# A change to a kernel

A Trainium2 kernel in Tile. Each change is traced through the code before it is run; then its result is given, and at the end why.

## The inputs

From the reference program:

~~~python
D_MODEL = 1024
BATCH = 1
SEQ = 128
DEPTH = 1
DEC_BATCH = 1
DEC_SEQ = 1024
PAST_LEN = 128
GRID_W = 64
MIX_WIDTH = D_MODEL
LRU_WIDTH = MIX_WIDTH // 2
LRU_BLOCKS = 8
LRU_BLOCK_W = LRU_WIDTH // LRU_BLOCKS
LRU_CONV_WIDTH = 4
LRU_CONV_PAD_LEFT = 2
LRU_C = 8.0
RET_WIDTH = MIX_WIDTH - LRU_WIDTH
RET_HEADS = 4
RET_HEAD_DIM = RET_WIDTH // RET_HEADS
RET_CHUNK = 128
IN_WIDTH = 2 * LRU_WIDTH + 4 * RET_WIDTH
FFN_HIDDEN = ((8 * D_MODEL // 3 + 127) // 128) * 128
FFN_CONV_WIDTH = 3
N_MOD = 6
EPS = 1e-6
kernel_name = 'hymba_rglru_retention_convffn_dit_step'
~~~

The reference program's inputs, by name, type and shape:

~~~text
x_prompt: float32 [1, 128, 1024]
x_sample: float32 [1, 1024, 1024]
state_lru_fw: float32 [1, 1, 512]
state_lru_bw: float32 [1, 1, 512]
state_ret_fw: float32 [1, 1, 4, 128, 128]
state_ret_bw: float32 [1, 1, 4, 128, 128]
c: float32 [1, 1024]
c_ctx: float32 [1024]
norm1_w: float32 [1, 1024]
w_mod: float32 [1, 1024, 6144]
b_mod: float32 [1, 6144]
w_in: float32 [1, 1024, 3072]
lru_conv_w: float32 [1, 4, 512]
lru_conv_b: float32 [1, 512]
lru_wa_fw: float32 [1, 8, 64, 64]
lru_ba_fw: float32 [1, 512]
lru_wx_fw: float32 [1, 8, 64, 64]
lru_bx_fw: float32 [1, 512]
lru_lambda_fw: float32 [1, 512]
lru_wa_bw: float32 [1, 8, 64, 64]
lru_ba_bw: float32 [1, 512]
lru_wx_bw: float32 [1, 8, 64, 64]
lru_bx_bw: float32 [1, 512]
lru_lambda_bw: float32 [1, 512]
ret_decay_fw: float32 [1, 4]
ret_decay_bw: float32 [1, 4]
ret_gn_w: float32 [1, 512]
w_out: float32 [1, 1024, 1024]
norm2_w: float32 [1, 1024]
ffn_w_gate: float32 [1, 1024, 2816]
ffn_w_up: float32 [1, 1024, 2816]
ffn_conv_w: float32 [1, 3, 3, 2816]
ffn_conv_b: float32 [1, 2816]
ffn_w_down: float32 [1, 2816, 1024]
final_norm_w: float32 [1024]
~~~

## The kernel

This version passes the check below.

~~~python
import numpy as np
import concourse.bass as bass
import concourse.tile as tile
from concourse import mybir
F32 = mybir.dt.float32
F32R = mybir.dt.float32r
BF16 = mybir.dt.bfloat16
AF = mybir.ActivationFunctionType
ALU = mybir.AluOpType
MUL, ADD, SUB = ALU.mult, ALU.add, ALU.subtract
D = 1024
T = 1152
NB = 3
BW = 384
NT = 9
KD = 8
LW = 512
FH = 2816
NF = 22
EPS = 1e-6
U = T
P_N1, P_N2, P_CW, P_CB, P_GB, P_LAM, P_H0, P_GN = 0, 8, 16, 32, 36, 52, 385, 68
P_BM, P_FW, P_FB, P_NE, P_DL, P_C, P_BG = 72, 104, 302, 324, 352, 353, 369
NP = 393
SEQ = ('c1 m0 p0 x0 h0 m1 x1 h1 m2 x2 w1 c0 m3 x3 m4 x4 w2 m5 x5 l0 m6 x6 w3 p1 m7 x7 | '
       'y0 s0 t1 y1 s1 t2 l1 y2 s2 t3 y3 s3 t4 y4 s4 t5 y5 s5 t6 y6 s6 t7 y7 s7 t8 t0')
WARM, NU, CD = 4, 14, 1
PIN0 = True
PIN1 = False
PINH = True
PINS = False
G0 = 0
ND = (0, 6)
CPIN = ()
M0 = 9
FB = (6, 0, 1)
EXTRA = ((4, 'l', 0), (20, 'g', 0))
PA, PB = (), ()
PINL = True
PRE = (10, 500, 100)
PM = [(m, k) for m in (1, 2, 3) for k in range(0, 8, 2)]
TORD = (1, 2, 3, 0, 4, 5, 6, 7, 8)
ORDER = ("R0 L0 R0 L0 R0 R0 R0 L0 L0 R1 L1 R1 R0 L1 R1 L1 R1 R1 R1 L2 "
         "R2 L1 R2 L2 R2 R3 L2 R2 R2 R2 R3 R3 L3 R3 R3 R3 L2 L3 L3 L3")
FIRST = (0, 12, 16, 8)
class Rot:
    def __init__(self, views):
        self.v, self.i = views, -1
    def __call__(self):
        self.i += 1
        return self.v[self.i % len(self.v)]
def body(tc, I, O):
    nc = tc.nc
    V, S, G, PE, Q = nc.vector, nc.scalar, nc.gpsimd, nc.tensor, nc.sync
    from contextlib import ExitStack
    ctx = ExitStack()
    with ctx:
        cp_ = ctx.enter_context(tc.tile_pool(name="cst", bufs=1))
        wp = ctx.enter_context(tc.tile_pool(name="wp", bufs=1))
        hp = ctx.enter_context(tc.tile_pool(name="hp", bufs=16))
        pp = ctx.enter_context(tc.tile_pool(name="pp", bufs=1, space=bass.MemoryType.PSUM))
        dp = ctx.enter_context(tc.tile_pool(name="dp", bufs=1, space=bass.MemoryType.DRAM))
        ps = pp.tile([128, 8, 512], F32, name="ps")
        ysc = dp.tile([NT, KD, 128, 128], F32, name="ysc")
        x2sc = dp.tile([NT, 128, D], F32, name="x2sc")
        rvec = dp.tile([2, 4, 128], F32, name="rvec")
        tvec = dp.tile([4, 256], F32, name="tvec")
        mrow = dp.tile([2, 2, D], F32, name="mrow")
        def new(n):
            uid[0] += 1
            return cp_.tile([128, n], F32, name="c%d" % uid[0])
        uid = [0]
        ident, par = new(128), new(NP)
        Ac1, Bc1, Ac2, Bc2 = (new(16) for _ in range(4))
        rcol, ecol = new(28), new(28)
        negsp, halfsp = new(8), new(8)
        stat, mh = new(32), new(8)
        nlru, b1c, gcol, mc = new(8), new(16), new(16), new(56)
        def wr():
            return wp.tile([128, 1024], F32, name="wr", tag="wr", bufs=4)
        def wh():
            return wp.tile([128, 1024], F32R, name="wh", tag="wh", bufs=3)
        def wl():
            return wp.tile([128, 1024], F32R, name="wl", tag="wl", bufs=3)
        def wg():
            return wp.tile([128, 1024], F32, name="wg", tag="g", bufs=2)
        def wt():
            return wp.tile([128, 1024], F32, name="wt", tag="wt", bufs=2)
        def ht_(n=U, dt=F32R, name="h"):
            return hp.tile([128, n], dt, name=name, tag="h")
        pj = tc.tile_pool(name="pj", bufs=1)
        pq = pj.__enter__()
        def u_(name, n=U, dt=F32):
            return pq.tile([128, n], dt, name=name, tag="u", bufs=NU)
        def t_(name, n, bufs):
            return pq.tile([128, n], F32, name=name, tag=name, bufs=bufs)
        def pc(o, n=1):
            return par[:, o:o + n]
        hh = [ht_(U + 2, name="hh") for _ in range(KD)]
        hl = [ht_(U + 2, name="hl") for _ in range(KD)]
        def b3(v):
            return v.rearrange("p (b n) -> p b n", b=NB)
        def psg(b0):
            return ps[:, b0:b0 + NB, 0:BW]
        gb = Rot([0, 3])
        sbk = Rot([6, 7])
        def mm(out, l, r, start, stop):
            PE.matmul(out, l, r, start=start, stop=stop, skip_group_check=True)
        after, last_load = None, [None]
        def prep(src, n=1024, new=None):
            with tc.high_priority(offset=PREP):
                raw, h, l = (a()[:, :n] for a in new or (wr, wh, wl))
                with tc.issue_after(after) if after else ExitStack():
                    last_load[0] = Q.dma_start(raw, src)
                S.activation(h, raw, AF.Copy)
                G.tensor_tensor(l, raw, h.bitcast(F32), SUB)
            return h, l
        def cols(b, shift):
            return slice(b * BW, (b + 1) * BW) if not shift else slice(0 if b == 0 else 2 + b * BW, 2 + (b + 1) * BW)
        def gemm_T(b0, w, xh, xl, shift=False):
            h, l = (a.rearrange("p (k m) -> p k m", m=128) for a in w)
            nk = len(xh)
            for k in range(nk):
                for i, (a, x) in enumerate(((h, xh), (h, xl), (l, xh))):
                    for b in range(NB):
                        o = slice(2 if shift and b else 0, BW + 2 if shift else BW)
                        mm(ps[:, b0 + b, o], a[:, k, :], x[k][:, cols(b, shift)],
                           k == 0 and i == 0, k == nk - 1 and i == 2)
        def mj():
            return pq.tile([128, D], BF16, name="mj")
        def order():
            return tc.issue_after(after) if after else ExitStack()
        def crow_load(c):
            with order():
                ld = Q.dma_start(crow[c], I["crow"][:, c * D:(c + 1) * D].to_broadcast([128, D]))
            S.activation(crow[c], crow[c], AF.Silu)
            return ld
        xs, xb, msc, msh = {}, {}, {}, {}
        def x_load(k):
            xs[k] = u_("xs")[:, BW:]
            with order():
                return Q.dma_start(xs[k], I["xt"][k, :, BW:])
        def y_load(k):
            xb[k] = t_(*YT[k])
            with order():
                return Q.dma_start(xb[k], I["xt"][k, :, :BW])
        def mod_load(k):
            msc[k] = wg() if k % 2 else wr()
            with order():
                return Q.dma_start(msc[k], I["wm"][0, k])
        def shift_load(k):
            msh[k] = wr()
            with order():
                return Q.dma_start(msh[k], I["wms"][k])
        def tok_load(t):
            raw = wg()
            with order():
                ld = Q.dma_start(raw, I["x"][t * 128:(t + 1) * 128])
            S.activation(raw, raw, AF.Square, accum_out=stat[:, t:t + 1])
            return ld
        def par_load(i):
            with order():
                return Q.dma_start(ident, I["ident"]) if i else Q.dma_start(par, I["par"])
        YT = [(n, BW, c) for n, c in (("kb", 2), ("qf", 1), ("qb", 1), ("am", 1), ("kb", 2), ("qf", 1), ("qb", 1), ("am", 1))]
        crow = [wt() for c in range(2)]
        ones = t_("so", 128, 1)
        V.memset(ones, 1.0)
        zero = t_("msk", BW, 1)
        V.memset(zero, 0.0)
        for _ in range(WARM):
            mm(ps[:, 0, :BW], zero[:, 0:128], zero, True, True)
        S.activation(mh, zero[:, 0:8], AF.Silu)
        V.memset(ecol, float(np.e))
        V.memset(mh, -0.5)
        PREP = 0
        wf, wf0, wx = [], [], []
        def wf_load(p, v=slice(0, D)):
            if v.start == 0:
                wf0.append(u_("wraw")[:, :D])
            with order():
                return Q.dma_start(wf0[p][:, v], I["wfirst"][p, :, v])
        def half_load(i):
            return wf_load(0, slice(i * 512, (i + 1) * 512))
        def wf_prep(k):
            p, v = k // 2, slice(k % 2 * 512, (k % 2 + 1) * 512)
            if k % 2 == 0:
                wf.append((wh(), wl()) if p < 3 else (u_("wf", D, F32R), u_("wf", D, F32R)))
            h, l = (a[:, v] for a in wf[p])
            S.activation(h, wf0[p][:, v], AF.Copy)
            tc.keep_in_program_order(V.tensor_tensor(l, wf0[p][:, v], h.bitcast(F32), SUB))
        def wl_load(i):
            raw = wr()
            wx.append(raw)
            with order():
                return Q.dma_start(raw, I["win"][EXTRA[i][0]])
        def wx_prep(i):
            h, l = u_("wf", D, F32R), u_("wf", D, F32R)
            wf.append((h, l))
            S.activation(h, wx[i], AF.Copy)
            tc.keep_in_program_order(V.tensor_tensor(l, wx[i], h.bitcast(F32), SUB))
        def loads(seq):
            nonlocal after
            for a in seq.split():
                ld = {"w": wf_load, "m": mod_load, "s": shift_load, "x": x_load, "y": y_load, "c": crow_load,
                      "p": par_load, "l": wl_load, "h": half_load, "t": tok_load}[a[0]](int(a[1])) or last_load[0]
                after = ld.ins
        seq = SEQ.split("|")
        loads(seq[0])
        def decays():
            sm = t_("sf", 128, 2)
            lamdec = pc(P_LAM, 16)
            na, y, s, s2, p = (sm[:, 16 * i:16 * i + 16] for i in range(1, 6))
            tc.keep_in_program_order(V.tensor_scalar(na, lamdec, -1.0, None, MUL))
            V.tensor_tensor(na, na, lamdec, ALU.min)
            G.tensor_tensor(y, ecol[:, 0:16], na, ALU.pow)
            V.tensor_scalar(s, y, 2.0, None, ADD)
            V.reciprocal(s, s)
            V.tensor_tensor(s, s, y, MUL)
            V.tensor_tensor(s2, s, s, MUL)
            V.tensor_scalar(p, s2, 1.0 / 15.0, None, MUL)
            for n in (13, 11, 9, 7, 5, 3):
                V.scalar_tensor_tensor(p, p, 1.0 / n, s2, ADD, MUL)
            V.scalar_tensor_tensor(p, p, 1.0, s, ADD, MUL)
            V.tensor_scalar(na, lamdec, -1.0, 0.0, MUL, ALU.max)
            V.scalar_tensor_tensor(p, p, 2.0, na, MUL, ADD)
            V.tensor_scalar(negsp, p[:, 0:8], -8.0, None, MUL)
            V.tensor_scalar(halfsp, p[:, 0:8], 4.0, None, MUL)
            ne = pc(P_NE, 28).rearrange("p (i h) -> p i h", h=4)
            rc = rcol.rearrange("p (i h) -> p i h", h=4)
            V.scalar_tensor_tensor(rc[:, 0:3], ne[:, 0:3], -1.0, p[:, None, 8:12].to_broadcast([128, 3, 4]), MUL, MUL)
            V.scalar_tensor_tensor(rc[:, 3:7], ne[:, 3:7], -1.0, p[:, None, 12:16].to_broadcast([128, 4, 4]), MUL, MUL)
            tc.keep_in_program_order(G.tensor_tensor(rcol, ecol, rcol, ALU.pow))
        def cond(v, k):
            return v.rearrange("p (c k) -> p c k", c=2)[:, :, k]
        def mod_dot(dst, k, raw, rows, junk, pin=False, cs=(1, 0), pool=()):
            for c in cs:
                if c in pool:
                    G.tensor_tensor(raw, raw, rows[c], MUL)
                    S.activation(raw, raw, AF.Copy, accum_out=dst[:, 8 * c + k:8 * c + k + 1])
                    continue
                i = V.scalar_tensor_tensor(junk if c == 1 else raw, raw, 1.0, rows[c], MUL, MUL,
                                           accum_out=dst[:, 8 * c + k:8 * c + k + 1])
                if pin and c == cs[0]:
                    tc.keep_in_program_order(i)
        S.activation(b1c[:, 0:8], pc(P_BM, 8), AF.Identity, bias=ones[:, 0:1])
        S.activation(b1c[:, 8:16], pc(P_BM + 24, 8), AF.Identity, bias=ones[:, 0:1])
        nb = t_("gsc", 8, 2)
        G.tensor_tensor(nb, b1c[:, 0:8], pc(P_N1, 8), MUL)
        SS = u_("ss")
        def scale(k, c, pin=False):
            mod_dot(Ac1, k, msc[k], crow, mj(), pin, cs=(c,), pool=(0,) if k in PA else ())
            a = Ac1[:, 8 * c + k:8 * c + k + 1]
            S.activation(a, a, AF.Identity, bias=nb[:, k:k + 1], scale=pc(P_N1 + k))
        def shift(k):
            mod_dot(Bc1, k, msh[k], crow, mj(), pool=(0,) if k in PB else ())
            sh, bm = cond(Bc1, k), pc(P_BM + 8 + k)
            S.activation(hh[k][:, 0:2], sh, AF.Identity, bias=bm)
            V.scalar_tensor_tensor(hl[k][:, 0:2], sh, bm, hh[k][:, 0:2].bitcast(F32), ADD, SUB)
        def modulate(k, c, src, lo, hi, pin=False):
            sc = Ac1[:, 8 * c + k:8 * c + k + 1]
            h = hh[k][:, 2 + lo:2 + hi]
            S.activation(h, src, AF.Copy, scale=sc)
            i = V.scalar_tensor_tensor(hl[k][:, 2 + lo:2 + hi], src, sc, h.bitcast(F32), MUL, SUB)
            if pin:
                tc.keep_in_program_order(i)
        def norm(blks, b):
            n = len(blks)
            t0, nt = 3 * blks[0], 3 * n
            ss, rs = stat[:, t0:t0 + nt], stat[:, 16 + t0:16 + t0 + nt]
            V.tensor_scalar(ss, ss, 1.0 / D, EPS, MUL, ADD)
            G.tensor_tensor(rs, ss, mh[:, 0:1].to_broadcast([128, nt]), ALU.pow)
            r = SS[:, t0 * 128:(t0 + nt) * 128]
            V.tensor_tensor(r.rearrange("p (t i) -> p t i", i=128), ident[:, None, :].to_broadcast([128, nt, 128]),
                            rs[:, :, None].to_broadcast([128, nt, 128]), MUL)
            for i, blk in enumerate(blks):
                mm(ps[:, b + i, 0:BW], ones, SS[:, blk * BW:(blk + 1) * BW], True, True)
            S.activation(r.rearrange("p (b n) -> p b n", b=n), ps[:, b:b + n, 0:BW], AF.Copy)
        def m_const(i, kind, c, src):
            d = mc[:, 2 * i:2 * i + 2]
            S.activation(d, src, AF.Copy, scale=128.0 ** -0.5 if kind == "k" else 1.0)
            if kind != "x":
                return [d]
            e = mc[:, 48 + 2 * c:50 + 2 * c]
            V.tensor_scalar(e, d, pc(P_CW + 8 + c), pc(P_CB + c), MUL, ADD)
            return [e, d]
        def m_func(kind, c):
            f = {"l": AF.Gelu_apprx_tanh, "g": AF.Silu}.get(kind, AF.Identity)
            sc = 128.0 ** -0.5 if kind == "k" else 1.0
            return ((f, pc(P_CW + 8 + c)), (f, 1.0)) if kind == "x" else ((f, sc),)
        def m_finish(kind, c, dst, cs, pin=False):
            for e, (d, (f, sc)) in enumerate(zip(dst, m_func(kind, c))):
                for n, v in enumerate((slice(0, 128), slice(128, T))):
                    i = S.activation(d[:, v], dst[-1][:, v], f, bias=cs[e][:, n:n + 1], scale=sc)
                    if pin:
                        tc.keep_in_program_order(i)
        def w_first(j, k):
            if j >= 4:
                return [v[:, k * 128:(k + 1) * 128] for v in wf[j]]
            return [v.rearrange("p (k j m) -> p k j m", k=2, j=4)[:, k % 2, j] for v in wf[k // 2]]
        def part(k, js, blks, bank, by_tile):
            prod = [(j, i, w, x) for j in js for i, (w, x) in enumerate(zip((0, 0, 1), (hh, hl, hh)))]
            prod = [p + (blk,) for p in (prod if by_tile else sorted(prod, key=lambda q: q[1])) for blk in blks]
            for j, i, w, x, blk in sorted(prod, key=lambda q: (q[1], q[4])) if k == 0 and len(blks) == 2 else prod:
                mm(ps[:, bank(j, blk), 2 if blk else 0:BW + 2], w_first(j, k)[w], x[k][:, cols(blk, True)],
                   k == 0 and i == 0, k == KD - 1 and i == 2)
        def sample(k):
            for lo, hi in ((BW, 2 * BW), (2 * BW, T)) if k == 0 else ((BW, T),):
                modulate(k, 1, xs[k][:, lo - BW:hi - BW], lo, hi, PINH)
        def block0(k):
            modulate(k, 0, xb[k][:, 0:128], 0, 128)
            modulate(k, 1, xb[k][:, 128:], 128, BW)
            shift(k)
        early, raws = {}, []
        wf_prep(0)
        scale(0, 1, True)
        for k in range(KD):
            if k < KD - 1:
                scale(k + 1, 1, True)
            sample(k)
            if k < KD - 1:
                wf_prep(k + 1)
            if k >= CD:
                scale(k - CD, 0, True)
            part(k, range(4), (1, 2), lambda j, blk: 2 * j + blk - 1, k == KD - 1)
        wx_prep(0)
        loads(seq[1])
        for k in range(KD - CD, KD):
            scale(k, 0)
        for j, kind in enumerate("xkvq"):
            early[FIRST[j]] = [u_(kind + "0") for _ in range(2 if kind == "x" else 1)]
        FK = tuple(zip(FIRST, "xkvq", (0,) * 4)) + EXTRA
        def raw_out(i, b):
            S.activation(early[i][-1][:, BW:].rearrange("p (b n) -> p b n", b=2), ps[:, b:b + 2, 2:BW + 2], AF.Copy)
        for j in range(4):
            raw_out(FIRST[j], 2 * j)
        for n, (i, kind, c) in enumerate(EXTRA):
            for k in range(KD):
                part(k, (4 + n,), (1, 2), lambda j, blk: 2 * n + blk - 1, False)
                if k % 2:
                    block0(4 * n + k // 2)
                if (n, k) == (0, 3):
                    wx_prep(1)
                if (n, k) == ND:
                    decays()
            early[i] = [u_("e")]
            raw_out(i, 2 * n)
        B0 = (4, 5, 6, 7, 0, 1)
        for k in range(KD):
            part(k, range(6), (0,), lambda j, blk: B0[j], k == KD - 1)
            if k == 5:
                norm((1, 2), 2)
                norm((0,), 2)
        def complete(j):
            i, kind, c = FK[j]
            b = B0[j]
            dst = early[i]
            cs = m_const(i, kind, c, ps[:, b, 0:2])
            V.tensor_tensor(dst[-1][:, :BW], ps[:, b, 2:BW + 2], SS[:, :BW], MUL)
            V.tensor_tensor(dst[-1][:, BW:], dst[-1][:, BW:], SS[:, BW:], MUL)
            if i in FIRST:
                m_finish(kind, c, dst, cs)
            else:
                late[i] = (kind, c, dst, cs)
        late = {}
        for j in range(6):
            complete(j)
        for _ in range(G0):
            gb()
        vec = t_("sf", 128, 2)[:, 0:16]
        V.tensor_scalar(vec[:, 0:4], rcol[:, 4:8], pc(P_DL), None, ADD)
        V.tensor_copy(vec[:, 4:8], rcol[:, 12:16])
        V.tensor_copy(vec[:, 8:12], rcol[:, 0:4])
        V.tensor_copy(vec[:, 12:16], rcol[:, 16:20])
        b = sbk()
        PE.transpose(ps[0:16, b, 0:128], vec, ident)
        vrow = t_("so", 128, 1)
        V.tensor_copy(vrow[0:16, :], ps[0:16, b, 0:128])
        for i in range(2):
            Q.dma_start(tvec[:, i * 128:(i + 1) * 128], vrow[4 * i:4 * i + 4, :])
            Q.dma_start(rvec[i], vrow[8 + 4 * i:12 + 4 * i, :])
        def mtile(i, kind, c):
            if i in early:
                if i in late:
                    m_finish(*late[i], pin=PINL)
                return early[i]
            dst = [u_(kind) for _ in range(2 if kind == "x" else 1)]
            w = prep(I["win"][i])
            g = gb()
            gemm_T(g, w, hh, hl, True)
            cs = m_const(i, kind, c, ps[:, g, 0:2])
            V.tensor_tensor(b3(dst[-1]), ps[:, g:g + NB, 2:BW + 2], b3(SS), MUL)
            m_finish(kind, c, dst, cs)
            return dst
        def mod_bg(m, k, dst, rows, junk, raw, pin=False):
            with tc.issue_after(after) if after and m < 4 else ExitStack():
                Q.dma_start(raw, I["wm"][m, k])
            mod_dot(dst, k, raw, rows, junk, pin, pool=(0,) if (m, k) in PM else ())
        def mod_gate(g, grow):
            for c in range(2):
                v = gcol[:, 8 * c:8 * c + 8]
                V.tensor_tensor(v, v, pc(P_BG + 8 * g, 8), ADD)
            b = sbk()
            PE.transpose(ps[0:16, b, 0:128], gcol, ident)
            S.activation(grow[0:16, 0:128], ps[0:16, b, 0:128], AF.Copy)
            Q.dma_start(mrow[g].rearrange("c (k n) -> (c k) n", n=128), grow[0:16, 0:128])
        todo = [(m, k) for m in (1, 2, 3) for k in range(KD)]
        def mod_step():
            if not todo:
                return
            m, k = todo.pop(0)
            with tc.high_priority(offset=PREP):
                mod_bg(m, k, (Bc2, Ac2, gcol)[m - 1], crow, mj(), wg(), True)
            if m == 1:
                V.tensor_scalar(cond(Bc2, k), cond(Bc2, k), pc(P_BM + 16 + k), None, ADD)
            elif m == 2:
                V.tensor_scalar(cond(Ac2, k), cond(Ac2, k), b1c[:, 8 + k:9 + k], pc(P_N2 + k), ADD, MUL)
        def lru(c):
            wgt = prep(I["wgate"][c], 512)
            xc, lx = mtile(c, "x", c)
            cw = [pc(P_CW + 4 * j + c) for j in range(4)]
            for j in (0, 1, 3):
                for lo, hi in ((0, 128), (128, T)):
                    s, e = (lo + 2 - j, hi) if j < 2 else (lo, hi - 1)
                    V.scalar_tensor_tensor(xc[:, s:e], lx[:, s + j - 2:e + j - 2], cw[j], xc[:, s:e], MUL, ADD)
            xh, xl = u_("xh", dt=F32R), u_("xl", dt=F32R)
            S.activation(xh, xc, AF.Copy)
            V.tensor_tensor(xl, xc, xh.bitcast(F32), SUB)
            yield
            gw = [a.rearrange("p (g m) -> p g m", m=128) for a in wgt]
            def gate(i, dst):
                g = gb()
                gemm_T(g, (gw[0][:, i, :], gw[1][:, i, :]), [xh], [xl])
                S.activation(b3(dst), psg(g), AF.Sigmoid, bias=pc(P_GB + 4 * i + c))
            bufs = []
            for d in range(2):
                bufs.append((u_("P"), u_("Q")))
                gate(2 * d, bufs[d][0])
                gate(2 * d + 1, bufs[d][1])
            yield
            for d in range(2):
                P, Qq = bufs[d]
                Tt = u_("T")
                ns, hs = negsp[:, 4 * d + c:4 * d + c + 1], halfsp[:, 4 * d + c:4 * d + c + 1]
                h0 = pc(P_H0 + 4 * d + c)
                S.activation(Tt, P, AF.Tanh, scale=hs)
                S.activation(P, P, AF.Exp, scale=ns)
                V.tensor_tensor(Qq, Qq, xc, MUL)
                V.scalar_tensor_tensor(Tt, P, 1.0, Tt, ADD, MUL)
                V.scalar_tensor_tensor(P, Tt, 2.0, Tt, SUB, MUL)
                S.activation(P, P, AF.Sqrt, scale=-1.0)
                V.tensor_scalar(Tt, Tt, -1.0, 1.0, MUL, ADD)
                V.tensor_tensor(Qq, Qq, P, MUL)
                if d == 0:
                    V.tensor_tensor_scan(P[:, 0:128], Tt[:, 0:128], Qq[:, 0:128], 0.0, MUL, ADD)
                    V.tensor_tensor_scan(P[:, 128:], Tt[:, 128:], Qq[:, 128:], h0, MUL, ADD)
                    V.tensor_copy(nlru[:, c:c + 1], P[:, 0:1])
                else:
                    V.tensor_tensor_scan(P[:, 0:128][:, ::-1], Tt[:, 0:128][:, ::-1], Qq[:, 0:128][:, ::-1],
                                         0.0, MUL, ADD)
                    V.tensor_tensor_scan(P[:, 128:][:, ::-1], Tt[:, 128:][:, ::-1], Qq[:, 128:][:, ::-1],
                                         h0, MUL, ADD)
                    V.tensor_copy(nlru[:, 4 + c:5 + c], P[:, 127:128])
            Pf, Pb = bufs[0][0], bufs[1][0]
            V.tensor_tensor(Pf, Pf, Pb, ADD)
            yield
            gl, = mtile(4 + c, "l", c)
            V.tensor_tensor(Pf, Pf, gl, MUL)
            Q.dma_start(ysc[:, 2 * c].rearrange("t p i -> p t i"), Pf.rearrange("p (t i) -> p t i", i=128))
            yield
        def ret(h):
            RK, = mtile(12 + h, "k", h)
            yield
            RV, = mtile(16 + h, "v", h)
            yield
            RVN, RSB, RSF = (u_(n) for n in ("rvn", "rsb", "rsf"))
            msk = t_("msk", BW, 1)
            tv = tvec[h:h + 1, :]
            Q.dma_start(msk[:, 0:128], bass.AP(tensor=tv.tensor, offset=tv.offset, ap=[[1, 128], [1, 128]]))
            for i in range(2):
                Q.dma_start(msk[:, 128 * (i + 1):128 * (i + 2)], rvec[i, h:h + 1].to_broadcast([128, 128]))
            mT, hf, hb = (msk[:, i * 128:(i + 1) * 128] for i in range(3))
            bc = lambda a: a[:, None, :].to_broadcast([128, 3, 128])
            tf, tb = rcol[:, 4 + h:5 + h], rcol[:, 20 + h:21 + h]
            gf, gbk = rcol[:, 8 + h:9 + h], rcol[:, 24 + h:25 + h]
            SB, SF = (v[:, 0:1024].rearrange("p (c e) -> p c e", e=128) for v in (RSB, RSF))
            Q.dma_start(SB[:, 7], I["sret"][1, h])
            Q.dma_start(SF[:, 0], I["sret"][0, h])
            tl = lambda v, t: v[:, t * 128:(t + 1) * 128]
            for blk in (2, 1, 0):
                b = sbk()
                for i in range(3):
                    PE.transpose(ps[:, b, i * 128:(i + 1) * 128], tl(RK, 3 * blk + i), ident)
                kb, kf = t_("kb", BW, 2), t_("qf", BW, 1)
                S.activation(kb, ps[:, b, 0:BW], AF.Copy, scale=tb)
                S.activation(kf, ps[:, b, 0:BW], AF.Copy, scale=tf)
                b = sbk()
                for i in range(3):
                    PE.transpose(ps[:, b, i * 128:(i + 1) * 128], tl(RV, 3 * blk + i), ident)
                S.activation(RVN[:, blk * BW:(blk + 1) * BW], ps[:, b, 0:BW], AF.Copy)
                ts = range(3 * blk, min(3 * blk + 3, 8))
                bb, bf = sbk(), sbk()
                for i in range(3):
                    if 3 * blk + i != 1:
                        mm(ps[:, bb, i * 128:(i + 1) * 128], tl(kb, i), tl(RVN, 3 * blk + i), True, True)
                for t in ts:
                    mm(ps[:, bf, t % 3 * 128:t % 3 * 128 + 128], tl(kf, t % 3), tl(RVN, t), True, True)
                for i in (2, 1, 0):
                    c = 3 * blk + i - 1
                    kv = ps[:, bb, i * 128:(i + 1) * 128]
                    if c > 0:
                        V.scalar_tensor_tensor(SB[:, c - 1], SB[:, c], gbk, kv, MUL, ADD)
                    elif c < 0:
                        so = t_("so", 128, 1)
                        V.tensor_copy(so, kv)
                        Q.dma_start(O["nret_bw"][h], so)
                lo = max(ts[0], 1)
                S.activation(SF[:, lo:ts[-1] + 1], ps[:, bf, lo % 3 * 128:(ts[-1] % 3 + 1) * 128].rearrange(
                    "p (c e) -> p c e", e=128), AF.Copy)
                if blk == 0:
                    so = t_("so", 128, 1)
                    S.activation(so, ps[:, bf, 0:128], AF.Copy)
                    Q.dma_start(O["nret_fw"][h], so)
            for c in range(7):
                V.scalar_tensor_tensor(SF[:, c + 1], SF[:, c], gf, SF[:, c + 1], MUL, ADD)
            yield
            RQ, = mtile(8 + h, "q", h)
            yield
            RG, = mtile(20 + h, "g", h)
            yield
            for blk in range(3):
                b = sbk()
                for i in range(3):
                    t = 3 * blk + i
                    mm(ps[:, b, i * 128:(i + 1) * 128], tl(RK, t), tl(RQ, t), True, True)
                am, qf, qb = t_("am", BW, 1), t_("qf", BW, 1), t_("qb", BW, 1)
                r3 = lambda v: v.rearrange("p (c n) -> p c n", n=128)
                V.tensor_tensor(r3(am), r3(ps[:, b, 0:BW]), bc(mT[:, ::-1]), MUL)
                qs = RQ[:, blk * BW:(blk + 1) * BW]
                V.tensor_tensor(r3(qf), r3(qs), bc(hf), MUL)
                V.tensor_tensor(r3(qb), r3(qs), bc(hb), MUL)
                bo = sbk()
                for i in range(3):
                    t = 3 * blk + i
                    c = t - 1
                    o = ps[:, bo, i * 128:(i + 1) * 128]
                    mm(o, tl(am, i), tl(RVN, t), True, c < 0)
                    if c >= 0:
                        mm(o, tl(qb, i), SB[:, c], False, False)
                        mm(o, tl(qf, i), SF[:, c], False, True)
                on = t_("kb", BW, 2)
                bnst, bnag, gsc = t_("bnst", 18, 2), t_("bnag", 6, 2), t_("gsc", 8, 2)
                ag = bnag.rearrange("p (c n) -> p c n", n=2)
                for i in range(3):
                    st = bnst[:, 6 * i:6 * i + 6]
                    V.bn_stats(st, ps[:, bo, i * 128:(i + 1) * 128])
                    V.bn_aggr(bnag[:, 2 * i:2 * i + 2], st)
                var, rstd = gsc[:, 0:3], gsc[:, 3:6]
                V.tensor_scalar(var, ag[:, :, 1], EPS, None, ADD)
                G.tensor_tensor(rstd, var, mh[:, 0:3], ALU.pow)
                for i in range(3):
                    V.tensor_scalar(tl(on, i), ps[:, bo, i * 128:(i + 1) * 128], bnag[:, 2 * i:2 * i + 1],
                                    rstd[:, i:i + 1], SUB, MUL)
                b = sbk()
                for i in range(3):
                    PE.transpose(ps[:, b, i * 128:(i + 1) * 128], tl(on, i), ident)
                sl = slice(blk * BW, (blk + 1) * BW)
                V.scalar_tensor_tensor(RG[:, sl], ps[:, b, 0:BW], pc(P_GN + h), RG[:, sl], MUL, MUL)
                Q.dma_start(ysc[3 * blk:3 * blk + 3, 2 * h + 1].rearrange("t p i -> p t i"),
                            RG[:, sl].rearrange("p (t i) -> p t i", i=128))
            yield
        gens = {"LR"[i] + str(c): f(c) for c in range(4) for i, f in enumerate((lru, ret))}
        for i, g in enumerate(ORDER.split()):
            PREP = PRE[1] if i >= PRE[0] else PRE[2]
            next(gens[g])
            if i >= M0:
                mod_step()
        assert not todo
        Q.dma_start(O["nlru"], nlru)
        mod_gate(0, t_("so", 128, 1))
        g1 = [wg(), wg()]
        pj.__exit__(None, None, None)
        fp = ctx.enter_context(tc.tile_pool(name="fp", bufs=1))
        h2 = [fp.tile([128, KD, U], F32R, name="h2%d" % i) for i in range(2)]
        h2h, h2l = ([v[:, k, :] for k in range(KD)] for v in h2)
        woh = [ht_(D, name="woh") for _ in range(KD)]
        wol = [ht_(D, name="wol") for _ in range(KD)]
        Y = {}
        def y_load(t, part):
            if part == 0:
                Y[t] = (wh(), wl())
            y, (h, l) = wr(), Y[t]
            sl = slice(0, 768) if part == 0 else slice(768, 1024)
            ks = slice(0, 6) if part == 0 else slice(6, 8)
            Q.dma_start(y[:, sl].rearrange("p (k i) -> p k i", i=128), ysc[t, ks].rearrange("k p i -> p k i"))
            S.activation(h[:, sl], y[:, sl], AF.Copy)
            V.tensor_tensor(l[:, sl], y[:, sl], h[:, sl].bitcast(F32), SUB)
        def wo_prep(k):
            raw = wr()
            Q.dma_start(raw, I["wout"][k])
            S.activation(woh[k], raw, AF.Copy)
            G.tensor_tensor(wol[k], raw, woh[k].bitcast(F32), SUB)
        def nat(pair, xh, xl, w_h, w_l, first, last, hs=(0, 1)):
            for h in hs:
                for i, (a, w) in enumerate(((xh, w_h), (xh, w_l), (xl, w_h))):
                    mm(ps[:, pair + h, :], a, w[:, h * 512:(h + 1) * 512], first and i == 0, last and i == 2)
        def y_mm(t, k, pair):
            h, l = Y[t]
            sl = slice(k * 128, (k + 1) * 128)
            nat(pair, h[:, sl], l[:, sl], woh[k], wol[k], k == 0, k == KD - 1)
        def post(t, pair):
            xv = wr()
            Q.dma_start(xv, I["x"][t * 128:(t + 1) * 128])
            tm = wt()
            c = 0 if t == 0 else 1
            V.tensor_tensor(tm.rearrange("p (h n) -> p h n", h=2), ps[:, pair:pair + 2, :],
                            g1[c].rearrange("p (h n) -> p h n", h=2), MUL)
            V.tensor_tensor(xv, xv, tm, ADD)
            Q.dma_start(x2sc[t], xv)
            ss, rs = stat[:, t:t + 1], stat[:, 16 + t:17 + t]
            S.activation(tm, xv, AF.Square, accum_out=ss)
            V.tensor_scalar(ss, ss, 1.0 / D, EPS, MUL, ADD)
            G.tensor_tensor(rs, ss, mh[:, 0:1], ALU.pow)
            V.tensor_scalar(tm, xv, rs, None, MUL)
            ht = fp.tile([128, KD, 128], F32, name="ht", tag="ht")
            for q in range(2):
                b = sbk()
                for i in range(4):
                    k = 4 * q + i
                    PE.transpose(ps[:, b, i * 128:(i + 1) * 128], tm[:, k * 128:(k + 1) * 128], ident)
                for i in range(4):
                    k = 4 * q + i
                    S.activation(ht[:, k], ps[:, b, i * 128:(i + 1) * 128], AF.Identity,
                                 bias=Bc2[:, 8 * c + k:8 * c + k + 1], scale=Ac2[:, 8 * c + k:8 * c + k + 1])
            w = [v[:, :, t * 128:(t + 1) * 128] for v in h2]
            V.tensor_copy(w[0], ht)
            V.tensor_tensor(w[1], ht, w[0].bitcast(F32), SUB)
        pr = Rot([0, 2, 4])
        for c in range(2):
            Q.dma_start(g1[c], mrow[0, c:c + 1].to_broadcast([128, D]))
        pairs = {}
        for t in range(3):
            pairs[t] = pr()
            y_load(t, 0)
        for k in range(6):
            wo_prep(k)
            for t in range(3):
                y_mm(t, k, pairs[t])
        wo_prep(6)
        wo_prep(7)
        for t in range(3):
            y_load(t, 1)
            for k in (6, 7):
                y_mm(t, k, pairs[t])
            post(t, pairs[t])
        y_load(3, 0)
        for t in range(3, NT):
            p_ = pr()
            if t + 1 < NT:
                y_load(t + 1, 0)
            y_load(t, 1)
            for k in range(KD):
                y_mm(t, k, p_)
            post(t, p_)
        acc = [ht_(D, F32, "acc") for t in range(NT)]
        A = [(ht_(name="ah"), ht_(name="al")) for _ in range(2)]
        gr, cvs = ht_(dt=F32, name="gr"), [ht_(dt=F32, name="cva") for _ in range(2)]
        rs3 = lambda v: v[:, 128:].rearrange("p (r c) -> p r c", c=64)
        def ffn_gate(n):
            cva = cvs[n % 2]
            w = prep(I["wffn"][n, 0])
            g = 0
            gemm_T(g, w, h2h, h2l)
            S.activation(b3(cva), psg(g), AF.Identity, bias=pc(P_FB + n), scale=pc(P_FW + 9 * n + 4))
            S.activation(b3(gr), psg(g), AF.Copy)
            gs, cs = rs3(gr), rs3(cva)
            for j in range(9):
                dr, dc = j // 3 - 1, j % 3 - 1
                if dr == 0 and dc == 0:
                    continue
                wt = pc(P_FW + 9 * n + j)
                rl, rh, cl, ch = max(0, -dr), 16 - max(0, dr), max(0, -dc), 64 - max(0, dc)
                o = cs[:, rl:rh, cl:ch]
                i = V.scalar_tensor_tensor(o, gs[:, rl + dr:rh + dr, cl + dc:ch + dc], wt, o, MUL, ADD)
                if n in CPIN and j == 0:
                    tc.keep_in_program_order(i)
                if dr == 0:
                    o = cva[:, max(0, -dc):128 - max(0, dc)]
                    V.scalar_tensor_tensor(o, gr[:, max(0, dc):128 - max(0, -dc)], wt, o, MUL, ADD)
            S.activation(cva, cva, AF.Gelu_apprx_tanh)
        def ffn_up(n):
            cva = cvs[n % 2]
            w = prep(I["wffn"][n, 1])
            g = 3
            gemm_T(g, w, h2h, h2l)
            with tc.high_priority(offset=150):
                V.tensor_tensor(b3(cva), b3(cva), psg(g), MUL)
            ah, al = A[n % 2] if n < NF - 1 else (h2h[0], h2l[0])
            S.activation(ah, cva, AF.Copy)
            V.tensor_tensor(al, cva, ah.bitcast(F32), SUB)
            return ah, al
        pf = Rot([6, 3, 0, 6, 3, 6, 0, 6, 0])
        AA = {}
        def down_mm(t, pair, n, w, first, last, hs=(0, 1)):
            ah, al = AA[n]
            sl = slice(t * 128, (t + 1) * 128)
            nat(pair, ah[:, sl], al[:, sl], w[0], w[1], first, last, hs)
        def hv(v):
            return v.rearrange("p (h n) -> p h n", h=2)
        def ffn_down(n):
            w = prep(I["wdown"][n])
            for t in range(NT):
                pair = pf()
                down_mm(t, pair, n, w, True, True)
                if n == 0:
                    V.tensor_copy(hv(acc[t]), ps[:, pair:pair + 2, :])
                else:
                    with tc.high_priority(offset=150):
                        V.tensor_tensor(hv(acc[t]), hv(acc[t]), ps[:, pair:pair + 2, :], ADD)
        ffn_gate(0)
        AA[0] = ffn_up(0)
        ffn_gate(1)
        ffn_down(0)
        ffn_gate(2)
        AA[1] = ffn_up(1)
        for n in range(2, NF):
            if n + 1 < NF:
                ffn_gate(n + 1)
            if n < NF - 2:
                ffn_down(n - 1)
            AA[n] = ffn_up(n)
            if n == 2:
                crow = [wt() for c in range(2)]
                for c in range(2):
                    crow_load(c)
            if 3 <= n < 11:
                mod_bg(4, n - 3, gcol, crow, fp.tile([128, D], BF16, name="mj2", tag="ht"), wr())
            if n == 11:
                mod_gate(1, wt())
                g2 = [wg(), wg()]
                for c in range(2):
                    Q.dma_start(g2[c], mrow[1, c:c + 1].to_broadcast([128, D]))
        fnw = wt()
        Q.dma_start(fnw, I["fnw"].to_broadcast([128, D]))
        def last_prep(n, h, l, fold):
            raw = wr()
            Q.dma_start(raw, I["wdown"][n])
            if fold:
                V.tensor_tensor(raw, raw, g2[1], MUL)
            S.activation(h, raw, AF.Copy)
            (G if fold else V).tensor_tensor(l, raw, h.bitcast(F32), SUB)
            return h, l
        def x2_add(t):
            x2 = wr()
            Q.dma_start(x2, x2sc[t])
            G.tensor_tensor(acc[t], acc[t], g2[0 if t == 0 else 1], MUL)
            G.tensor_tensor(acc[t], acc[t], x2, ADD)
        def out_tile(t, w, more=None):
            pair = pf()
            halves = 1 if t < NT - 1 else 2
            ss, rs = stat[:, t:t + 1], stat[:, 16 + t:17 + t]
            part = stat[:, 30:32]
            for h in range(halves):
                for i in range(3):
                    down_mm(t, pair, NF - 3 + i, w[i], i == 0, i == 2, (0, 1) if halves == 1 else (h,))
                sl = slice(0, D) if halves == 1 else slice(h * 512, (h + 1) * 512)
                p = ps[:, pair:pair + 2, :] if halves == 1 else ps[:, pair + h:pair + h + 1, :]
                v = lambda a: a[:, sl].rearrange("p (h n) -> p h n", n=512)
                with tc.high_priority(offset=150):
                    if t == 0:
                        tm = wr()
                        V.tensor_tensor(v(tm), p, v(g2[0]), MUL)
                        V.tensor_tensor(acc[t], acc[t], tm, ADD)
                    else:
                        V.tensor_tensor(v(acc[t]), v(acc[t]), p, ADD)
                S.activation(cvs[0][:, sl], acc[t][:, sl], AF.Square, scale=1.0 / 32,
                             accum_out=ss if halves == 1 else part[:, h:h + 1])
                if halves > 1 and h == 0:
                    G.tensor_tensor(cvs[1][:, sl], acc[t][:, sl], fnw[:, sl], MUL)
            if halves > 1:
                with tc.high_priority(offset=150):
                    V.scalar_tensor_tensor(ss, part[:, 0:1], EPS, part[:, 1:2], ADD, ADD)
                    G.tensor_tensor(rs, ss, mh[:, 0:1], ALU.pow)
            else:
                V.tensor_scalar(ss, ss, EPS, None, ADD)
                G.tensor_tensor(rs, ss, mh[:, 0:1], ALU.pow)
            dst = O["yp"] if t == 0 else O["ys"][(t - 1) * 128:t * 128]
            if halves > 1:
                S.activation(acc[t][:, 0:512], cvs[1][:, 0:512], AF.Copy, scale=rs)
            def finish(h, n, pin=False):
                sl = slice(h * n, (h + 1) * n)
                if halves == 1 or h:
                    i = V.scalar_tensor_tensor(acc[t][:, sl], acc[t][:, sl], rs, fnw[:, sl], MUL, MUL)
                    if pin:
                        tc.keep_in_program_order(i)
                Q.dma_start(dst[:, sl], acc[t][:, sl])
            if t == TORD[-2]:
                finish(0, 512)
                return lambda: finish(1, 512, True)
            if more:
                more()
            for h in range(halves):
                finish(h, D // halves)
        last = [last_prep(n, wh(), wl(), True) for n in range(NF - 3, NF)]
        tiles = TORD
        for t in tiles[:4]:
            x2_add(t)
        last0 = [last_prep(NF - 3 + i, h2h[1 + i][:, :D], h2l[1 + i][:, :D], False) for i in range(3)]
        for t in tiles[4:]:
            x2_add(t)
        more = None
        for t in tiles:
            more = out_tile(t, last if t else last0, more)
_OUTS = {"yp": (128, D), "ys": (1024, D), "nlru": (128, 8), "nret_fw": (4, 128, 128), "nret_bw": (4, 128, 128)}
def _pack(inputs):
    f = {k: np.asarray(v, dtype=np.asarray(v).dtype) for k, v in inputs.items()}
    col = lambda a, n: np.asarray(a).reshape(n, 128).T
    d = {}
    d["x"] = np.concatenate([f["x_prompt"][0], f["x_sample"][0]], 0)
    d["xt"] = d["x"].T.reshape(8, 128, T)
    par = np.zeros((128, NP), np.float32)
    def put(o, a):
        par[:, o:o + a.shape[1]] = a
    put(P_N1, col(f["norm1_w"][0], 8))
    put(P_N2, col(f["norm2_w"][0], 8))
    put(P_CW, col(f["lru_conv_w"][0], 16))
    put(P_CB, col(f["lru_conv_b"][0], 4))
    for i, n in enumerate(("lru_ba_fw", "lru_bx_fw", "lru_ba_bw", "lru_bx_bw")):
        put(P_GB + 4 * i, col(f[n][0], 4))
    for i, s in enumerate(("fw", "bw")):
        put(P_LAM + 4 * i, col(f["lru_lambda_" + s][0], 4))
        put(P_H0 + 4 * i, col(f["state_lru_" + s][0, 0], 4))
    put(P_LAM + 8, np.repeat(np.concatenate([f["ret_decay_fw"], f["ret_decay_bw"]], 1), 128, axis=0))
    put(P_GN, col(f["ret_gn_w"][0], 4))
    bm = f["b_mod"][0].reshape(6, D)
    for i, m in enumerate((1, 0, 3, 4)):
        put(P_BM + 8 * i, col(bm[m], 8))
    put(P_FW, f["ffn_conv_w"][0].reshape(9, NF, 128).transpose(2, 1, 0).reshape(128, 9 * NF))
    put(P_FB, col(f["ffn_conv_b"][0], NF))
    p = np.arange(128, dtype=np.float32)
    ne = np.stack([p + 1, 127 - p, 0 * p + 128, p + 1, 128 - p, p, 0 * p + 128], 1)
    put(P_NE, np.repeat(ne, 4, axis=1))
    par[127, P_DL] = 1.0
    for i, m in enumerate((2, 5)):
        put(P_BG + 8 * i, col(bm[m], 8))
    put(P_C, np.stack([col(f["c_ctx"], 8), col(f["c"][0], 8)], 2).reshape(128, 16))
    d["par"] = par
    d["ident"] = np.eye(128, dtype=np.float32)
    wm = f["w_mod"][0].reshape(D, 6, 8, 128).transpose(1, 2, 3, 0)
    d["wm"] = wm[[1, 3, 4, 2, 5]]
    d["wms"] = wm[0]
    d["crow"] = np.concatenate([f["c_ctx"], f["c"][0]]).reshape(1, 2 * D)
    d["win"] = f["w_in"][0].reshape(8, 128, 24, 128).transpose(2, 1, 0, 3).reshape(24, 128, 1024)
    d["wfirst"] = d["win"][list(FIRST)].reshape(4, 128, 4, 2, 128).transpose(2, 1, 3, 0, 4).reshape(4, 128, 1024)
    wg = np.zeros((4, 128, 4, 128), np.float32)
    for i, n in enumerate(("lru_wa_fw", "lru_wx_fw", "lru_wa_bw", "lru_wx_bw")):
        for b in range(8):
            s = 64 * (b % 2)
            wg[b // 2, s:s + 64, i, s:s + 64] = f[n][0, b]
    d["wgate"] = wg.reshape(4, 128, 512)
    d["sret"] = np.stack([f["state_ret_fw"][0, 0], f["state_ret_bw"][0, 0]])
    d["wout"] = f["w_out"][0].reshape(2, 4, 128, D).transpose(1, 0, 2, 3).reshape(8, 128, D)
    g, u = (f[n][0].reshape(8, 128, NF, 128).transpose(2, 1, 0, 3).reshape(NF, 128, 1024)
            for n in ("ffn_w_gate", "ffn_w_up"))
    d["wffn"] = np.stack([g, u], 1)
    d["wdown"] = f["ffn_w_down"][0].reshape(NF, 128, D)
    d["fnw"] = f["final_norm_w"].reshape(1, D)
    return {k: np.ascontiguousarray(v) for k, v in d.items()}
def kernel(**inputs):
    import concourse.bacc as bacc
    from concourse.bass_utils import run_bass_kernel_spmd
    arrays = _pack(inputs)
    nc = bacc.Bacc("TRN2", target_bir_lowering=False, num_devices=1)
    I = {n: nc.dram_tensor("in_" + n, a.shape, mybir.dt.from_np(a.dtype), kind="ExternalInput").ap()
         for n, a in arrays.items()}
    O = {n: nc.dram_tensor("out_" + n, s, F32, kind="ExternalOutput").ap() for n, s in _OUTS.items()}
    with tile.TileContext(nc, schedule_with_timeline_sim=True) as tc:
        body(tc, I, O)
    r = run_bass_kernel_spmd(nc, [{"in_" + n: a for n, a in arrays.items()}], core_ids=[0]).results[0]
    o = {n: np.asarray(r["out_" + n]) for n in _OUTS}
    nl = o["nlru"].reshape(128, 2, 4).transpose(1, 2, 0).reshape(2, 1, 1, LW)
    return (o["yp"][None], o["ys"][None], np.ascontiguousarray(nl[0]), np.ascontiguousarray(nl[1]),
            o["nret_fw"][None, None], o["nret_bw"][None, None])
~~~

## The check

Each version is built for the chip and then run in the instruction-level simulator with its race detector on. The run must end, and the outputs must be finite and agree with the reference within bounds. A version can fail by a data race, a semaphore race, a deadlock, NaN or inf, wrong values, a read of memory that it has not written, or a refusal by the build. The simulator fills memory that was never written with NaN and refuses most reads of bytes that still belong to an earlier tile. Tile gives a tile its slot at its first write; tiles of one tag take their slots in the order in which the code first writes them, while other ready work may be reordered; a deadlock over slots is found when the kernel is built.

## Change 1, to the kernel above

~~~diff
--- before.py
+++ after.py
@@ -40,7 +40,7 @@
 PRE = (10, 500, 100)
 PM = [(m, k) for m in (1, 2, 3) for k in range(0, 8, 2)]
 TORD = (1, 2, 3, 0, 4, 5, 6, 7, 8)
-ORDER = ("R0 L0 R0 L0 R0 R0 R0 L0 L0 R1 L1 R1 R0 L1 R1 L1 R1 R1 R1 L2 "
+ORDER = ("L1 R0 L0 R0 L0 R0 R0 R0 L0 L0 R1 R1 R1 R0 L1 L1 R1 R1 R1 L2 "
          "R2 L1 R2 L2 R2 R3 L2 R2 R2 R2 R3 R3 L3 R3 R3 R3 L2 L3 L3 L3")
 FIRST = (0, 12, 16, 8)
 class Rot:
~~~

### Trace

1. One hunk, in `ORDER`. `L1`, formerly at index 10, moves to index 0, so the new head is `L1 R0 L0 R0 L0 R0 R0 R0 L0 L0 R1 R1 R1 R0 L1 L1 ...`. The step count per generator is unchanged. The order of first writes alters for tags `u` (14 slots), `wr`, `wh`, `wl`, `kb`, `msk`, and for the rotations `gb` and `sbk`.

2. Counts: `L1` occurs at 0, 14, 15 and once in the second string, four in all, matching the four yields of `lru`. R1 has its six. `assert not todo` depends on the number of indices from `M0 = 9` on, which is the same 31. No StopIteration follows.

3. Do the weight slots survive? Step `L1` calls `prep(I["wgate"][1], 512)` and then `prep(I["win"][1])`, taking two of three `wh`/`wl` slots. `L0` takes the third for `wgate[0]`. The `win[1]` and `wgate[0]` pairs come free after their gemms, so R1's k and v at indices 10 and 11 can use them while `wgate[1]` stays held until index 14. Slots come from a free pool, so this closes.

4. Tag `u` before index 0: `SS` is read by each later `mtile` whose index is not in `early`, so it stays. `early` holds x0 (two tiles: xc0, lx0), k0, v0, q0, and two `e` tiles for indices 4 and 20. That is 1 + 5 + 2 = 8. The `xs`, `wraw` and `wf` tiles end with `part` and their preparation. Six slots are free.

5. Index 0, `L1`: index 1 is not in `early`, so `dst = [u_(kind) for _ in range(2 ...)]` takes two (10), then `xh, xl` two more (12). `lx` ends after the convolution: 11. Left over are xc1, xh1, xl1. The gates that read xh1 and xl1 come only at index 14, and xc1 is read after that.

6. Index 2, `L0`: x0 is early, so only xh0, xl0 are new: 13; lx0 ends: 12. Index 4, `L0` step two: `bufs.append((u_("P"), u_("Q")))` twice needs four, but two slots are free. Is this already a stop? P0 and Q0 fill 14. Gates 2 and 3 use PSUM groups freed by the activations of gates 0 and 1, so their gemms can finish before P1 has a slot. Then xh0 and xl0 are released and P1, Q1 fit. It closes at exactly 14: SS, xc0, k0, v0, q0, e4, e20, xc1, xh1, xl1, P0, Q0, P1, Q1.

7. Index 5, R0 step three: `RVN, RSB, RSF = (u_(n) ...)` needs three. First writes are in code order: `Q.dma_start(SB[:, 7], ...)`, `Q.dma_start(SF[:, 0], ...)`, then the RVN activation. What can release a slot? In `L0` step three, `V.tensor_tensor(Qq, Qq, xc, MUL)` does not need `Tt`, so both passes may run early and free xc0. RSB takes it. RSF and RVN are still without slots.

8. Each remaining holder is tested. v0 needs the RV transposes of all three blocks; the banks 6 and 7 rotate, and block 2's bank 7 is emptied only by the copy into RVN, which has no slot. k0 and q0 are read by the scores of R0 step six, through the same banks and after the state work. P0, Q0, P1, Q1 need `Tt`, whose first write follows RSB, RSF and RVN in tag order. e4 is multiplied with Pf, which needs the scans; e20 ends in R0 step six. xh1 and xl1 need four L1 gates; with two PSUM groups the third needs an activation into L1's P, later in the tag order. xc1 waits for the same gates. SS serves each later `mtile` whose index is not in `early`.

9. Does the same count explain the earlier order? There index 4 (R0 step three) begins with 8 + 2 − 1 + 4 − 2 = 11 live, plus 3 = 14, exactly `NU`. The new order adds xc1, xh1, xl1, making 17, of which only xc0 can be given back.

10. Forecast: the slot cycle of tag `u` at R0's state step is met on every schedule, since first writes of a tag keep code order. RSF waits for a slot whose holders all wait on RVN, `Tt` or later tiles. The weight slots and PSUM rotations show no earlier fault. The build should report a deadlock.

Verdict before the run: it deadlocks (chance of passing: 4 in 100).

### Result

The version deadlocked.

~~~text
DeadlockException: Deadlock detected!
Tile wg_1383 (needed by I-1384, InstDMACopy from kernel.py::396) is waiting for a slot of tag 'g' of pool 'wp' (bufs=2); all of that tag's slots are held by wg_1204, wg_1294.
Tile msk_1392 (needed by I-1393, InstDMACopy from kernel.py::478) is waiting for a slot of tag 'msk' (without tag= or offset=, a tile's tag is its name) of pool 'pj' (bufs=1); all of that tag's slots are held by msk_1094.
Tile qb_1517 (needed by I-1520, InstTensorTensor from kernel.py::540) is waiting for a slot of tag 'qb' (without tag= or offset=, a tile's tag is its name) of pool 'pj' (bufs=1); all of that tag's slots are held by qb_1481.
Tile rsf_1093 (needed by I-1099, InstDMACopy from kernel.py::487) is waiting for a slot of tag 'u' of pool 'pj' (bufs=14); all of that tag's slots are held by P_1047, P_1069, Q_1048, Q_1070, e_644, e_730, k0_526, q0_528, rsb_1092, ss_176, v0_527, x_934, xh_1027, xl_1028.
Tile wh_1975 (needed by I-1978, InstActivation from kernel.py::115) is waiting for a slot of tag 'wh' (without tag= or offset=, a tile's tag is its name) of pool 'wp' (bufs=3); all of that tag's slots are held by wh_1679, wh_1768, wh_929.
Tile wr_2266 (needed by I-2269, InstDMACopy from kernel.py::114) is waiting for a slot of tag 'wr' (without tag= or offset=, a tile's tag is its name) of pool 'wp' (bufs=4); all of that tag's slots are held by wr_1974, wr_1982, wr_2085, wr_2174.
If the tiles on a line above must be live at the same time, raise bufs= for their tag or give some of them another tag.
  line 876, in kernel: with tile.TileContext(nc, schedule_with_timeline_sim=True) as tc:
~~~

## Trying a fix

Steps 7 to 9 hold: `rsf_1093` waits in `ret`, while `x_934`, `xh_1027` and `xl_1028` (L1's) and L0's four `P`/`Q` tiles fill the 14 `u` slots with `rsb_1092`. L0 must finish before R0's state step, and R0 before R1's.

~~~diff
--- before.py
+++ after.py
@@ -41,5 +41,5 @@
 PM = [(m, k) for m in (1, 2, 3) for k in range(0, 8, 2)]
 TORD = (1, 2, 3, 0, 4, 5, 6, 7, 8)
-ORDER = ("L1 R0 L0 R0 L0 R0 R0 R0 L0 L0 R1 R1 R1 R0 L1 L1 R1 R1 R1 L2 "
+ORDER = ("L1 R0 L0 R0 L0 L0 L0 R0 R0 R0 R1 R1 R0 L1 R1 L1 R1 R1 R1 L2 "
          "R2 L1 R2 L2 R2 R3 L2 R2 R2 R2 R3 R3 L3 R3 R3 R3 L2 L3 L3 L3")
 FIRST = (0, 12, 16, 8)
~~~

`L1` stays first. L0's gates still reach exactly 14 slots, but the next `u` tile is now `T`, which takes xc0's slot. After L0, eight tiles live and R0's state step needs three more, giving 11. R1's state step would have made 15 before R0 ended; it now follows R0. From index 11 the order equals the passing one. The risk is the full tag during L0's gates and scans. Chance of passing: 88 in 100.

The patched version passed the check.

The run confirms that the order builds and agrees with the reference, in the simulator and not on a chip. The patch cures the fault. It keeps `L1` first and gives up R0's state step ahead of L0's last two steps. "L0 must finish" is too strong: by the same count L0's third step leaves ten live, and three more fit. The tiles listed fill eight of the 14 slots, not all. R1's later state step was not tested alone.

## Why change 1 failed

The check's text gives the rule: tiles of one tag are first written in code order. So a full tag stays full when every holder's last use waits, directly or through other waits, for the blocked tile or for a tile of the tag first written after it. In the kernel at the top, L1's first step came after both R0's state step and L0's scans, so its three long-lived tiles never added to that peak.

On a chip. The build stops while the instructions are being ordered, so no program exists and nothing reaches a chip.

The trace in hindsight. The forecast was right. Steps 7 to 9 decided it; the holders in the message match step 6's list with xc0 replaced by RSB.

Step 1, "`L1`, formerly at index 10, moves to index 0, so the new head is", is incomplete: that move alone gives `R1 R1 R0 L1 R1 L1`; an `R1` also moved, from 14 to 12. Its list of tags is off too: of the steps in `ORDER`, only the state steps take `msk`, and their order R0, R1, R2, R3 is unchanged, while `qf` is missing, since R1's state step now comes before R0's last step. Neither slip bears on the cycle, which closes at index 5. The patched version puts that `R1` back to 14, after R0's last step.

Step 8, "block 2's bank 7 is emptied only by the copy into RVN", names the wrong bank. The `vec` transpose takes 6, RK's block 2 takes 7, RV's takes 6. The argument survives.

The result settles that xh0, xl0 and xc0 were released, and that RSF, not RSB, stuck.

To carry over. When a step order over tiles of one tag changes, recount at each request the live tiles against `bufs`, including tiles that a moved step leaves alive until a much later one. Then test for each holder whether its last use needs the blocked tile or one of the tag first written after it.
